# A change to a kernel

A Trainium2 kernel in raw Bass. Each change is traced through the code before it is run; then its result is given, and at the end why.

## The inputs

From the reference program:

~~~python
D_MODEL = 1024
BATCH = 1
SEQ = 4096
DEPTH = 1
DEC_BATCH = 8
DEC_SEQ = 1
PAST_LEN = 1024
PAGE_SIZE = 128
HEAD_DIM = 64
N_FOX_HEADS = 6
W_FOX = N_FOX_HEADS * HEAD_DIM
SSM_GROUP = 16
N_SSM_GROUPS = 24
W_SSM = N_SSM_GROUPS * SSM_GROUP
SSM_STATE = 64
N_MEM_HEADS = 4
W_MEM = N_MEM_HEADS * HEAD_DIM
N_MEM = 256
W_MIX = W_FOX + W_SSM + W_MEM
IN_SIZES = (W_FOX, W_FOX, W_FOX, N_FOX_HEADS, W_FOX, W_SSM, W_SSM, W_MEM, W_MEM)
D_IN = sum(IN_SIZES)
Q_BLOCK = 128
RMS_EPS = 1e-6
POOL_NUM = 5
POOL_DEN = 4
DT_MIN = 1e-3
DT_MAX = 1e-1
FORGET_BIAS_INIT = 2.0
kernel_name = 'hymba_fox_s5_memory_decoder_step'
~~~

The reference program's inputs, by name, type and shape:

~~~text
x_prompt: float32 [1, 4096, 1024]
x_sample: float32 [8, 1, 1024]
mem_prompt: float32 [1, 256, 1024]
cache_k: float32 [1, 80, 128, 6, 64]
cache_v: float32 [1, 80, 128, 6, 64]
cache_logf: float32 [1, 80, 128, 6]
state_ssm: float32 [1, 8, 24, 64, 2]
cache_mem_k: float32 [1, 8, 256, 4, 64]
cache_mem_v: float32 [1, 8, 256, 4, 64]
page_table: int32 [8, 8]
g_norm: float32 [1, 1024]
w_in: float32 [1, 1024, 2822]
b_f: float32 [1, 6]
lam_re: float32 [1, 24, 64]
lam_im: float32 [1, 24, 64]
log_dt: float32 [1, 24]
b_re: float32 [1, 24, 64, 16]
b_im: float32 [1, 24, 64, 16]
c_re: float32 [1, 24, 16, 64]
c_im: float32 [1, 24, 16, 64]
d_skip: float32 [1, 24, 16]
w_glu: float32 [1, 384, 384]
b_glu: float32 [1, 384]
g_mem: float32 [1, 1024]
w_mem_kv: float32 [1, 1024, 512]
w_out: float32 [1, 1024, 1024]
g_final: float32 [1024]
~~~

## The kernel

This version passes the check below. Parts that the changes do not touch are left out, as marked.

~~~python
from contextlib import ExitStack
import concourse.bass as bass
from concourse import mybir
F32 = mybir.dt.float32
F32R = mybir.dt.float32r
BF16 = mybir.dt.bfloat16
I32 = mybir.dt.int32
ALU = mybir.AluOpType
ACT = mybir.ActivationFunctionType
AX = mybir.AxisListType
P = 128
D = 1024
T = 4096
HD = 64
NF, WF = 6, 384
# ... lines 16 to 27 left out
def at(per, i, n):
    return per * (i + 1) + n
# ... lines 30 to 71 left out
class SsmConstants:
    NTG, NRG = 2, 4
# ... lines 74 to 258 left out
    def turn_tables(self, c, g0):
        M, A_, S_ = ALU.mult, ALU.add, ALU.subtract
        pool, tt, done, m_ = self.pool, self.tt, self.done, self.NTG
        gs = slice(g0, g0 + m_)
        uc, us = self.uc[:, gs], self.us[:, gs]
        pool.wait_ge(self.stored, 16 * self.n_stored)
        gp = self.part[:, 0:m_ * O_R].rearrange("p (g w) -> p g w", w=O_R)
        tmp = self.tmp[:, 0:m_ * NCH // 2].rearrange("p (g w) -> p g w", g=m_)
# ... lines 267 to 269 left out
        for j in range(self.ND):
            m = 1 << j
            sh = [P, m_, m]
# ... lines 273 to 281 left out
    def state_tables(self, c, g0):
        M, A_, S_ = ALU.mult, ALU.add, ALU.subtract
        pool, tt, done, m_ = self.pool, self.tt, self.done, self.NRG
        gs = slice(g0, g0 + m_)
# ... lines 286 to 290 left out
        sc = [P, m_, GC]
        b16 = self.tmp[:, 0:m_ * GC].rearrange("p (g c) -> p g c", c=GC)
# ... lines 293 to 318 left out
def project_prompt(nc, c, x_prompt, w_in, g_norm, k_out, v_out, ssm_c, a, o, past):
    TB = 512
# ... lines 321 to 705 left out
                        act.wait_ge(f_stored[slot], at(FPER, tb, 16 * (fm // FS)))
                        out, r0 = fstage[:, slot, :], m * P
                        if name == "u":
                            act.activation(out.rearrange("p (t n) -> p t n", n=NCB), bank[:].rearrange("p (n t) -> p t n", t=STEP),
                                           ACT.Copy).then_inc(evac_done, 1)
                            act.wait_ge(evac_done, at(NO, tb, n + 1))
                            act.dma_start(c.u_ft[r0:r0 + P, :, bass.ds(tb * NCB, NCB)], out.rearrange("p (t n) -> p t n", n=NCB)
                                          ).then_inc(f_stored[slot], 16)
                        else:
                            dram, row, scale = dest[name]
                            act.activation(out, bank[:], ACT.Silu if scale is None else ACT.Copy,
                                           scale=1.0 if scale is None else scale).then_inc(evac_done, 1)
                            act.wait_ge(evac_done, at(NO, tb, n + 1))
                            act.dma_start(dram[row + r0:row + r0 + P, bass.ds(tb * TB, TB)], out).then_inc(f_stored[slot], 16)
                        fm += 1
                    if n in turn_after and not last:
                        high(tb + 1, 1 - j, turn_after[n])
                    if last and m == (0 if si else 1):
                        act.wait_ge(sx_proj, si + 1)
                        if si:
                            act.wait_ge(sx_sum, 2 * si)
                        for r in range(SXQ):
                            act.activation(zq[:, r, 0:w], c.bank[si % 2][32 * r:32 * r + 8, 0:w], ACT.Copy).then_inc(sx_evac, 1)
                        act.wait_ge(sx_sum, 2 * (si + 1))
                        if name == "v":
                            act.activation(c.flogit[0:8, T // P, :], zst[:, si % 2, WF:WF + NF], ACT.Copy).then_inc(f_new, 1)
                        act.dma_start(c.zs[:, c0:c0 + w], zst[:, si % 2, 0:w]).then_inc(z_stored[si % 2], 16)
                        if name in z_out:
                            act.dma_start(z_out[name].rearrange("l b o h d -> (l b o) (h d)"), zst[:, si % 2, 0:WF]
                                          ).then_inc(z_stored[si % 2], 16)
                    if last and n + 1 == seg_end[NSEG - 3]:
                        act.wait_ge(f_dve, 3)
                        act.activation(fez, fza, ACT.Exp).then_inc(f_act, 1)
                        act.wait_ge(f_act, 1)
                        act.activation(fsp, fez, ACT.Ln, bias=1.0).then_inc(f_act, 1)
            blocks(act, body)
            for j in range(2):
                act.wait_ge(z_stored[j], z_at[NSEG - 2 + j])
            for sem_ in f_stored:
                act.wait_ge(sem_, at(FPER, NTB, 0))
            for sem_ in t_stored:
                act.wait_ge(sem_, at(TPER, NTB, 0))
def fox_prompt(nc, c, k_out, v_out):
    NB = T // 512
    NT = T // P
    KG = 4
    NG = NT // KG
    LASTB = NB - 1
    QS = 4
    SB, XB, NPRE, TB, OB, DB = 2, 2, 3, 5, 6, 7
    PS = 2 * KG
    HQ = 256
    k_h = k_out.rearrange("l o (t p) h d -> (l o h) p t d", p=P)
    v_h = v_out.rearrange("l o (g t p) h d -> (l o h) g p t d", p=P, t=KG)
    q_h = c.q_t.rearrange("(h d) t -> h d t", d=HD)
    g_h = c.gate_t.rearrange("(h d) t -> h d t", d=HD)
    m_h = c.mix_t.rearrange("(h d) t -> h d t", d=HD)
    c_h = c.negc_rows.rearrange("h (o t) -> h o t", o=1)
    pre = [(b, r, ch, 512 if ch < b else (r + 1) * P) for b in range(NB) for r in range(4) for ch in range(b + 1)]
    pre_end = [4 * (b + 1) * (b + 2) // 2 for b in range(NB)]
    NPR = len(pre)
    steps = [(b, r) for b in range(NB) for r in range(b + 1)]
    NST = len(steps)
    NMN = KG * NST
    begins = [steps.index((b, 0)) for b in range(NB)]
    ends = [steps.index((b, b)) for b in range(NB)]
    def q_from(s, i):
        b, r = steps[s]
        return i * P if r == b else 0
    COUNTS = {s: n for s, n in zip(range(1, 26), (5, 5, 6) + (5,) * 4 + (5, 5, 5, 5, 4) + (5, 5, 5, 5, 4, 4) + (5, 5, 5, 5, 4, 4, 4))}
    NEXT = {30: 4, 31: 4, 32: 4, 33: 5, 34: 5, 35: 2}
    first, at_ = {}, pre_end[2]
    for st_, n_ in COUNTS.items():
        first[st_] = (0, at_, at_ + n_)
        at_ += n_
    assert at_ == NPR
    at_ = 0
    for st_, n_ in NEXT.items():
        first[st_] = (1, at_, at_ + n_)
        at_ += n_
# ... lines 786 to 799 stand in the diff
        for kind_, ahead_, m_, bank_ in uses:
            if turn_ == 0:
                k_, at_head, m2 = latest[bank_]
                held[kind_, m_] = (k_, at_head - ahead_, m2)
            latest[bank_] = (kind_, turn_ + ahead_, m_)
    ROWS_MID = {4: 3, 8: 4, 13: 5, 19: 6, 26: 7}
    ROWS_END = {31: 0, 33: 1, 35: 2}
    SPLIT = {2: (0, 4), 6: (0, 5), 9: (0, 6), 14: (0, 7), 18: (1, 0), 24: (1, 1), 29: (1, 2)}
    TURN = {29 + g: g for g in range(6)}
    FOLD = {(ends[b] + 3) % NST: b for b in range(NB)}
    FINISH = {(ends[b] + 4) % NST: b for b in range(NB)}
    COPY = {(ends[b] + 2) % NST: b for b in range(NB)}
    GS = 4
    groups = [list(range(begins[b] + r, min(begins[b] + r + GS, ends[b] + 1))) for b in range(NB) for r in range(0, b + 1, GS)]
    NGR = len(groups)
    group_of = {st: n for n, g_ in enumerate(groups) for st in g_}
    last_group = [group_of[ends[b]] for b in range(NB)]
    TOTAL = {(g_[-1] + 2) % NST: n for n, g_ in enumerate(groups)}
    NPS = 12
    with ExitStack() as s:
        def sb(name, shape, dt=F32):
            return s.enter_context(nc.sbuf_tensor(name, shape, dt))
        def sem(name):
            return nc.alloc_semaphore(name)
        q2 = sb("q2", [P, 2, 512])
        qhi = sb("qhi", [P, QS, 512], F32R)
        qlo = sb("qlo", [HD + 2, QS, 512], F32R)
        qone = sb("qone", [HD + 2, QS, 512], F32R)
        ktok = sb("ktok", [P, NT, HD])
        khl = sb("khl", [P, NT, 2, HD])
        kst = sb("kst", [P, T], F32R)
        kone = sb("kone", [HD + 2, T], F32R)
        v = sb("v_tok", [P, NT, HD])
        gate = sb("gate_a", [P, NB, HQ])
        ncol = sb("ncol", [P, NT])
        p = sb("p", [P, PS, 512])
        pm = sb("pm", [P, 2, 4, NB])
        nm = sb("nm", [P, 2, 4])
        mrow = sb("mrow", [4, QS, P], F32R)
        ps = sb("p_pairs", [P, NPS, 512])
        osb, dsb = sb("o_parts", [P, 2, 512]), sb("d_parts", [P, 512])
        zero, sel, halves = sb("zero_w", [P, HD]), sb("sel_w", [P, HD]), sb("halves_w", [P, HD])
        rec = sb("rec", [P, HQ])
        on = sb("on", [P, HQ])
        og = sb("og", [P, 2, HQ])
        q_in = [sem("q_in0"), sem("q_in1")]
        g_in = [sem(f"g_in{b}") for b in range(NB)]
        k_in, ones_set, w_set = sem("k_in"), sem("ones_set"), sem("w_set")
        c_in, ncol_set, k_part, q_part = sem("c_in"), sem("ncol_set"), sem("k_part"), sem("q_part")
        PIECES = (0, 1, 3, NG)
        qone_set, k_first_in = sem("qone_set"), [sem(f"k_first_in{i}") for i in range(3)]
        v_in = [sem(f"v_in{g}") for g in range(NG)]
        q_ready, khl_done, ktr, kst_done, kone_done = (sem(n) for n in ("q_ready", "khl_done", "ktr", "kst_done", "kone_done"))
        pre_s, pre_max, nm_done, nm_tr, mrow_done = (sem(n) for n in ("pre_s", "pre_max", "nm_done", "nm_tr", "mrow_done"))
        m_in = [sem(f"m_in{j}") for j in range(QS)]
        sc, ex, pv = sem("scores"), sem("exp_done"), sem("pv_done")
        paired, totaled = sem("paired"), sem("totaled")
        o_copied, d_copied, folded = sem("o_copied"), sem("d_copied"), sem("folded")
        s_turn = sem("store_turn")
        o_rec, o_norm, o_gated = sem("o_rec"), sem("o_norm"), sem("o_gated")
        o_stored = [sem("o_stored0"), sem("o_stored1")]
        block = s.enter_context(nc.Block())
        def heads(engine, body):
            for h in range(NF):
                body(h, h == 0, h == NF - 1)
        @block.sync
        def _(sp):
            def load_q(h, b):
                sp.dma_start(q2[0:HD, b % 2, :], q_h[h, :, 512 * b:512 * (b + 1)]).then_inc(q_in[b % 2], 16)
                sp.dma_start(q2[HD:P, b % 2, :], q_h[h, :, 512 * b:512 * (b + 1)]).then_inc(q_in[b % 2], 16)
                for r in range(2):
                    t0 = 512 * b + HQ * r
                    sp.dma_start(gate[HD * r:HD * (r + 1), b, :], g_h[h, :, t0:t0 + HQ]).then_inc(g_in[b], 16)
            def load_q_after(h, b, nh, nb):
                sp.wait_ge(q_ready, 3 * (NB * h + b + 1))
                load_q(nh, nb)
            def load_c(h):
                if not (isinstance(h, int) and h == 0):
                    sp.wait_ge(pre_s, NPR * h)
                sp.dma_start(kone[HD + 1:HD + 2, :].bitcast(F32), c_h[h]).then_inc(c_in, 16)
            def load_v(h, g):
                sp.dma_start(v[:, KG * g:KG * (g + 1), :], v_h[h, g]).then_inc(v_in[g], 16)
            def m_row(h, b):
                sp.wait_ge(mrow_done, NB * h + b + 1)
                sp.dma_start(qlo[HD:HD + 1, b % QS, :].bitcast(F32), mrow[:, b % QS, :].bitcast(F32)).then_inc(m_in[b % QS], 16)
            def store(h, b, n):
                sp.wait_ge(o_gated, NB * h + n + 1)
# ... lines 887 to 891 left out
            def body(h, is_first, last):
                for st in range(NST):
# ... lines 894 to 912 left out
                        if b == LASTB:
                            if not is_first:
                                store(h, b, -1)
                        else:
                            store(h, b, b)
                    if not last and st == begins[LASTB] - 1:
                        load_c(h + 1)
                    if not last and st > begins[LASTB] + 1:
                        g = st - 1 - begins[LASTB]
                        sp.wait_ge(pv, at(NMN, h, KG * st - KG))
                        load_v(h + 1, g - 1)
                if not last:
                    sp.wait_ge(pv, at(NMN, h + 1, -KG))
                    load_v(h + 1, NG - 2)
                    m_row(h + 1, ROWS_END[NST - 1])
            def load_k_piece(i):
                t0, t1 = KG * PIECES[i], KG * PIECES[i + 1]
                sp.dma_start(ktok[:, t0:t1, :], k_h[0, :, t0:t1]).then_inc(k_first_in[i], 16)
            load_k_piece(0)
            load_q(0, 0)
            load_k_piece(1)
            load_c(0)
            load_q(0, 1)
            load_k_piece(2)
            for g in range(NG):
                load_v(0, g)
            load_q_after(0, 0, 0, 2)
            m_row(0, 0)
            load_q_after(0, 1, 0, 3)
            m_row(0, 1)
            m_row(0, 2)
            load_q_after(0, 2, 0, 4)
            load_q_after(0, 3, 0, 5)
            heads(sp, body)
            store(NF, LASTB, -1)
            for j in range(2):
                sp.wait_ge(o_stored[j], at(32 * NB // 2, NF, 0))
        @block.gpsimd
        def _(pool):
            pool.memset(kone[HD:HD + 1, :].bitcast(F32), 1.0).then_inc(ones_set, 1)
            pool.wait_ge(ones_set, 1)
            pool.tensor_copy(ncol[:], c.negc[:, 0, :]).then_inc(ncol_set, 1)
            pool.wait_ge(ncol_set, 1)
            pool.memset(zero[:], 0.0).then_inc(w_set, 1)
            pool.memset(sel[:], 0.0).then_inc(w_set, 1)
            pool.wait_ge(w_set, 2)
            for g in range(4):
                pool.memset(sel[32 * g:32 * g + 1, :], 1.0).then_inc(w_set, 1)
                pool.wait_ge(w_set, 3 + g)
            for r in range(2):
                pool.tensor_copy(halves[HD * r:HD * (r + 1), :], c.ident[HD * r:HD * (r + 1), HD * r:HD * (r + 1)]).then_inc(w_set, 1)
                pool.wait_ge(w_set, 7 + r)
        @block.vector
        def _(dve):
            dve.sem_inc(pre_max, 2 * NPR)
            dve.sem_inc(o_norm, NB)
            dve.sem_inc(paired, 2 * NST)
            for j in range(2):
                dve.sem_inc(o_stored[j], 32 * NB // 2)
            def split_k(h):
                dve.wait_ge(k_in, 16 * h)
                dve.tensor_copy(khl[:, :, 0, :].bitcast(F32R), ktok[:]).then_inc(khl_done, 1)
                dve.wait_ge(khl_done, 2 * h + 1)
                dve.tensor_tensor(khl[:, :, 1, :].bitcast(F32R), ktok[:], khl[:, :, 0, :], ALU.subtract).then_inc(khl_done, 1)
            def split_q(h, b):
                n, d = 3 * (NB * h + b), b % QS
                dve.wait_ge(q_in[b % 2], 32 * (NB // 2 * h + b // 2 + 1))
                dve.tensor_copy(qhi[:, d, :], q2[:, b % 2, :]).then_inc(q_ready, 1)
                dve.wait_ge(q_ready, n + 1)
                dve.tensor_copy(qone[0:HD, d, :], qhi[0:HD, d, :].bitcast(F32)).then_inc(q_ready, 1)
                dve.tensor_tensor(qlo[0:HD, d, :], q2[0:HD, b % 2, :], qhi[0:HD, d, :].bitcast(F32), ALU.subtract).then_inc(q_ready, 1)
            def k_one(h, g):
                dve.wait_ge(kst_done, NG * h + g + 1)
                dve.tensor_copy(ncol[:, KG * g:KG * (g + 1)], c.negc[:, h, KG * g:KG * (g + 1)]).then_inc(kone_done, 1)
                dve.tensor_copy(kone[0:HD, 512 * g:512 * (g + 1)], kst[0:HD, 512 * g:512 * (g + 1)].bitcast(F32)
                                ).then_inc(kone_done, 1)
            def maxima(h, n0, n1):
                for n in range(n0, n1):
                    b, r, ch, w = pre[n]
# ... lines 992 to 998 stand in the diff
                        dve.tensor_reduce(nm[:, b % 2, :], pm[:, b % 2, :, 0:b + 1], AX.X, ALU.max, negate=True
                                          ).then_inc(nm_done, 1)
            def row(h, b):
                dve.wait_ge(nm_tr, NB * h + b + 1)
                dve.tensor_copy(mrow[:, b % QS, :], c.bank[TB][0:4, 0:P]).then_inc(mrow_done, 1)
            def normalize(h, b):
                dve.wait_ge(folded, NB * h + b + 1)
                dve.reciprocal(rec[:], c.bank[TB][:, HQ:2 * HQ]).then_inc(o_rec, 1)
                dve.wait_ge(o_rec, NB * h + b + 1)
                dve.tensor_tensor(on[:], c.bank[TB][:, 0:HQ], rec[:], ALU.mult).then_inc(o_norm, 1)
            def gated(h, b, bb):
                dve.wait_ge(o_norm, at(NB, h, b + 1))
                dve.wait_ge(g_in[bb], 32 * (h + (1 if b >= 0 else 0)))
                dve.wait_ge(o_stored[bb % 2], at(32 * NB // 2, h, 32 * (b // 2)))
                dve.tensor_tensor(og[:, bb % 2, :], on[:], gate[:, bb, :], ALU.mult).then_inc(o_gated, 1)
            def pairs(h, st):
                used = group_of[st - NPS // 2] if st >= NPS // 2 else group_of[st - NPS // 2 + NST] - NGR
                for i in range(2):
                    n = KG * st + 2 * i
                    q0, q1 = q_from(st, 2 * i), q_from(st, 2 * i + 1)
                    out = ps[:, (2 * st + i) % NPS, :]
                    dve.wait_ge(ex, at(NMN, h, n + 2))
                    dve.wait_ge(totaled, at(4 * NGR, h, 4 * (used + 1)))
                    if q1 > q0:
                        dve.tensor_copy(out[:, q0:q1], p[:, n % PS, q0:q1])
                    dve.tensor_tensor(out[:, q1:512], p[:, n % PS, q1:512], p[:, (n + 1) % PS, q1:512], ALU.add).then_inc(paired, 1)
            def body(h, is_first, last):
                for st in range(NST):
                    if st == 0 and not is_first:
                        dve.wait_ge(sc, NMN * h)
                        split_q(h, 3)
                    b = FINISH.get(st)
                    if b == LASTB:
                        b = None if is_first else -1
                    if b is not None:
                        normalize(h, b)
                    ahead, n0, n1 = first.get(st, (0, 0, 0))
                    if last and ahead:
                        n1 = n0
                    head_ = h + ahead
                    maxima(head_, n0, min(n0 + 1, n1))
                    if b is not None:
                        gated(h, b, b % NB)
                    maxima(head_, n0 + 1, n1)
                    if st or not is_first:
                        pairs(h, st - 1)
                    if st in ROWS_MID:
                        row(h, ROWS_MID[st])
                    if st in SPLIT and not (last and SPLIT[st][0]):
                        up, qb = SPLIT[st]
                        dve.wait_ge(sc, NMN * h + KG * (ends[(qb - QS) % NB] + 1))
                        split_q(h + up, qb)
                    if not last:
                        if st == 27:
                            split_k(h + 1)
                        if st in TURN:
                            k_one(h + 1, TURN[st])
                        if st == NST - 1:
                            k_one(h + 1, NG - 2)
                            k_one(h + 1, NG - 1)
                        if st in ROWS_END:
                            row(h + 1, ROWS_END[st])
            def split_k_piece(i):
                t0, t1 = KG * PIECES[i], KG * PIECES[i + 1]
                dve.wait_ge(k_first_in[i], 16)
                dve.tensor_copy(khl[:, t0:t1, 0, :].bitcast(F32R), ktok[:, t0:t1]).then_inc(k_part, 1)
                dve.wait_ge(k_part, 2 * i + 1)
                ins = dve.tensor_tensor(khl[:, t0:t1, 1, :].bitcast(F32R), ktok[:, t0:t1], khl[:, t0:t1, 0, :], ALU.subtract)
                ins.then_inc(k_part, 1)
                if i + 2 == len(PIECES):
                    dve.wait_ge(k_part, 2 * i + 2)
                    dve.sem_inc(khl_done, 2)
            def low_q(b):
                dve.wait_ge(q_part, 2 * (b + 1))
                dve.tensor_tensor(qlo[0:HD, b, :], q2[0:HD, b % 2, :], qhi[0:HD, b, :].bitcast(F32), ALU.subtract).then_inc(q_ready, 3)
            dve.memset(qone[HD:HD + 2, :, :].bitcast(F32), 1.0).then_inc(qone_set, 1)
            dve.wait_ge(qone_set, 1)
            dve.memset(qone[HD:HD + 1, :, :].bitcast(F32), 0.0).then_inc(qone_set, 1)
            split_k_piece(0)
            low_q(0)
            split_k_piece(1)
            maxima(0, 0, pre_end[0])
            low_q(1)
            maxima(0, pre_end[0], pre_end[0] + 4)
            row(0, 0)
            split_k_piece(2)
            maxima(0, pre_end[0] + 4, pre_end[1])
            low_q(2)
            maxima(0, pre_end[1], pre_end[1] + 4)
            row(0, 1)
            maxima(0, pre_end[1] + 4, pre_end[2])
# ... lines 1090 to 1096 left out
        def _(act):
# ... lines 1098 to 1103 left out
            def copy_sums(h, b, st):
                act.wait_ge(pv, at(NMN, h, KG * (st - 1)))
# ... lines 1106 to 1108 left out
            def copy_totals(h, b):
                act.wait_ge(totaled, at(4 * NGR, h, 4 * (last_group[b] + 1) if b >= 0 else 0))
                if not (isinstance(h, int) and h == 0 and b == 0):
                    act.wait_ge(folded, NB * h + b)
                act.activation(dsb[:], c.bank[DB][:], ACT.Copy).then_inc(d_copied, 1)
            def body(h, is_first, last):
                for st, (b, r) in enumerate(steps):
                    for i in range(KG):
                        n = KG * st + i
                        if i == 0 and r == 0:
                            act.wait_ge(kone_done, 2 * (NG * h + b + 1))
                        if i == 0:
                            act.wait_ge(pv, at(NMN, h, KG * (st - 1)))
                            act.wait_ge(paired, at(2 * NST, h, 2 * (st - 1)))
                        act.wait_ge(sc, NMN * h + n + 1)
                        q0 = q_from(st, i)
                        act.activation(p[:, n % PS, q0:512], c.bank[score_bank[n]][:, q0:512], ACT.Exp,
                                       bias=ncol[:, KG * r + i:KG * r + i + 1]).then_inc(ex, 1)
                        if i == 1 and st in COPY:
                            if COPY[st] < LASTB:
                                copy_sums(h, COPY[st], st)
                            elif not is_first:
                                copy_sums(h, -1, st)
                        if i == 1 and st in FOLD:
                            if FOLD[st] < LASTB:
                                copy_totals(h, FOLD[st])
                            elif not is_first:
                                copy_totals(h, -1)
                        if i == 1 and st == NST - 1 and not last:
                            k_turned(h + 1, NG - 2)
                    if not last and st in TURN:
                        k_turned(h + 1, TURN[st])
                if not last:
                    k_turned(h + 1, NG - 1)
            def high_q(b):
                act.wait_ge(q_in[b % 2], 32 * (b // 2 + 1))
                act.activation(qhi[:, b, :], q2[:, b % 2, :], ACT.Copy).then_inc(q_part, 1)
                act.wait_ge(q_part, 2 * b + 1)
                if b == 0:
                    act.wait_ge(qone_set, 2)
                act.activation(qone[0:HD, b, :], qhi[0:HD, b, :].bitcast(F32), ACT.Copy).then_inc(q_part, 1)
            def k_first(g):
                src = c.bank[OB + g % 2]
                act.wait_ge(ktr, g + 1)
                act.activation(kst[:, 512 * g:512 * (g + 1)], src[:], ACT.Copy).then_inc(kst_done, 1)
                act.activation(kone[0:HD, 512 * g:512 * (g + 1)], src[0:HD, :], ACT.Copy).then_inc(kone_done, 2)
            high_q(0)
            k_first(0)
            high_q(1)
            k_first(1)
            k_first(2)
            high_q(2)
            k_first(3)
            high_q(3)
            for g in range(4, NG):
                k_first(g)
            act.wait_ge(ncol_set, 1)
            heads(act, body)
            copy_sums(NF, -1, 1)
            copy_totals(NF, -1)
        @block.tensor
        def _(pe):
            pe.sem_inc(pv, NMN)
            pe.sem_inc(totaled, 4 * NGR)
            def bank_t_free(h, use):
                kind, n = use
                if kind == "rows":
                    pe.wait_ge(mrow_done, NB * h + n + 1)
                elif kind == "keys":
                    pe.wait_ge(kst_done, NG * h + n + 1)
                else:
                    pe.wait_ge(o_norm, at(NB, h, n + 1))
            def turn_k(h, g):
                pe.wait_ge(khl_done, 2 * (h + 1))
                for t in range(KG):
                    tr = pe.transpose(c.bank[TB][:, t * P:(t + 1) * P],
                                      khl[:, KG * g + t, :, :].rearrange("p a d -> p (a d)"), c.ident[:])
                tr.then_inc(ktr, 1)
            def maxima_to_rows(h, b):
                pe.wait_ge(nm_done, NB * h + b + 1)
                pe.transpose(c.bank[TB][0:4, 0:P], nm[:, b % 2, :], c.ident[:]).then_inc(nm_tr, 1)
            def bank_free(h, kind, n):
                was, dh, m = held[kind, n]
                if was == "score":
# ... lines 1193 to 1208 stand in the diff
                        mm = pe.matmul(bank[:, w - P:w], c.identb[:], c.mask_qk[:], start=False, stop=True,
                                       skip_group_check=True)
                    mm.then_inc(pre_s, 1)
            def sums(h, st):
                b, r = steps[st]
                n0 = KG * st
                if r == 0:
                    pe.wait_ge(o_copied, at(NB, h, b))
                if r == b:
                    pe.wait_ge(v_in[b], 16 * (h + (1 if st >= 0 else 0)))
                for i in range(KG):
                    pe.wait_ge(ex, at(NMN, h, n0 + i + 1))
                    q0 = q_from(st, i)
                    half = i % 2
                    rows = slice(HD * half, HD * (half + 1))
                    pe.matmul(c.bank[OB][rows, q0:512], v[:, KG * r + i, :], p[:, (n0 + i) % PS, q0:512],
                              start=(r == 0 and q0 == 0), stop=(r == b and i >= 2), skip_group_check=True).then_inc(pv, 1)
                    if b == 0 and i == 0:
                        pe.matmul(c.bank[OB][HD:P, :], zero[:], p[:, n0 % PS, :], start=True, stop=False, skip_group_check=True)
            def totals(h, gr):
                of_ = groups[gr]
                b, r = steps[of_[0]]
                shift = 0 if gr >= 0 else NST
                if r == 0:
                    pe.wait_ge(d_copied, at(NB, h, b if gr >= 0 else b - NB))
                pe.wait_ge(paired, at(2 * NST, h, 2 * (of_[-1] - shift + 1)))
                tiles = [(st - shift, i) for st in of_ for i in range(2)]
                if b < 2:
                    for k in range(1, 4):
                        pe.matmul(c.bank[DB][32 * k:32 * (k + 1), :], zero[:, 0:32], ps[:, 2 * tiles[0][0] % NPS, :], start=True, stop=False,
                                  skip_group_check=True, tile_position=(0, 32 * k))
                for k, (st, i) in enumerate(tiles):
                    q0, row = q_from(st, 2 * i), 32 * (k % 4)
                    mm = pe.matmul(c.bank[DB][row:row + 32, q0:512], c.ones[:, 0:32], ps[:, (2 * st + i) % NPS, q0:512],
                                   start=(r == 0 and k < 4 and (k == 0 or b >= 2)), stop=True, skip_group_check=True,
                                   tile_position=(0, row))
                mm.then_inc(totaled, 4)
            def fold(h, b):
                pe.wait_ge(o_copied, at(NB, h, b + 1))
                pe.wait_ge(d_copied, at(NB, h, b + 1))
                for w, x, t0 in ((halves, osb[:, b % 2], 0), (sel, dsb, HQ)):
                    for r in range(2):
                        mm = pe.matmul(c.bank[TB][HD * r:HD * (r + 1), t0:t0 + HQ], w[:], x[:, HQ * r:HQ * (r + 1)],
                                       start=True, stop=True, skip_group_check=True)
                mm.then_inc(folded, 1)
            def body(h, is_first, last):
                use = (h, ("rows", 2))
                for st, (b, r) in enumerate(steps):
                    if r == 0:
                        pe.wait_ge(m_in[b % QS], 16 * (NB // QS * h + b // QS + 1))
                    ahead, n0, n1 = first.get(st, (0, 0, 0))
                    if last and ahead:
                        n1 = n0
                    cut = cuts(n0, n1)
                    for i in range(KG):
                        n, j = KG * st + i, KG * r + i
                        q0 = q_from(st, i)
                        bank = c.bank[score_bank[n]]
                        bank_free(h, "score", n)
                        pe.matmul(bank[:, q0:512], kst[:, j * P:(j + 1) * P], qhi[:, b % QS, q0:512], start=True, stop=False)
                        mm = pe.matmul(bank[:, q0:512], kone[0:HD + 1, j * P:(j + 1) * P], qlo[0:HD + 1, b % QS, q0:512],
                                       start=False, stop=True)
                        if r == b:
                            mm = pe.matmul(bank[:, q0:q0 + P], c.identb[:], c.mask_kq[:], start=False, stop=True,
                                           skip_group_check=True)
                        mm.then_inc(sc, 1)
                        first_pass(h + ahead, cut[i], cut[i + 1])
                        if i == 0 and st == NST - 1 and not last:
                            bank_t_free(*use)
                            turn_k(h + 1, NG - 2)
                            use = (h + 1, ("keys", NG - 2))
                    if st in ROWS_MID:
                        bank_t_free(*use)
                        maxima_to_rows(h, ROWS_MID[st])
                        use = (h, ("rows", ROWS_MID[st]))
                    if not last and (st in TURN or st == NST - 1):
                        g = TURN.get(st, NG - 1)
                        bank_t_free(*use)
                        turn_k(h + 1, g)
                        use = (h + 1, ("keys", g))
                    if st or not is_first:
                        sums(h, st - 1)
                    if st in TOTAL and (groups[TOTAL[st]][-1] < st or not is_first):
                        totals(h, TOTAL[st] - (0 if groups[TOTAL[st]][-1] < st else NGR))
                    if st in FOLD and (FOLD[st] < LASTB or not is_first):
                        fb = FOLD[st] if FOLD[st] < LASTB else -1
                        bank_t_free(*use)
                        fold(h, fb)
                        use = (h, ("fold", fb))
                    if not last and st in ROWS_END:
                        bank_t_free(*use)
                        maxima_to_rows(h + 1, ROWS_END[st])
                        use = (h + 1, ("rows", ROWS_END[st]))
            def turn_first(g):
                pe.wait_ge(k_part, 2 * min(i for i in range(1, len(PIECES)) if g < PIECES[i]))
                if g >= 2:
                    pe.wait_ge(kone_done, 2 * (g - 1))
                for t in range(KG):
                    tr = pe.transpose(c.bank[OB + g % 2][:, t * P:(t + 1) * P],
                                      khl[:, KG * g + t, :, :].rearrange("p a d -> p (a d)"), c.ident[:])
                tr.then_inc(ktr, 1)
# ... lines 1310 to 1327 stand in the diff
            pe.wait_ge(w_set, 8)
            pe.wait_ge(kone_done, 2 * NG)
            heads(pe, body)
            sums(NF, -1)
            totals(NF, -1)
            pe.wait_ge(o_norm, at(NB, NF, -1))
            fold(NF, -1)
def memory_prompt(nc, c, mem, g_mem, w_kv, mk_out, mv_out):
    NB = T // 512
    MT = NMEM // P
    NHP = NM // 2
    with ExitStack() as s:
        def sb(name, shape, dt=F32):
            return s.enter_context(nc.sbuf_tensor(name, shape, dt))
        def sem(name):
            return s.enter_context(nc.semaphore(name))
        x = sb("mem_x", [P, MT, D])
        w = sb("mem_w", [P, KD, 2 * WM])
        gm = sb("mem_g", [P, KD])
        xt = sb("mem_xt", [P, KD, NMEM])
        junk = sb("mem_junk", [P, D], BF16)
        ss, rin, rstd = sb("mem_ss", [P, MT]), sb("mem_rin", [P, MT]), sb("mem_rstd", [P, MT])
        kv = sb("mem_kv", [P, MT, 2 * WM])
        kt = sb("mem_kt", [P, 2, NMEM])
        q = sb("mem_q", [P, 2, 2, 512])
        gate = sb("mem_gate", [P, 2, NHP, 512])
        nmax, tot, rtot = sb("mem_nmax", [P, 2, NM]), sb("mem_tot", [P, 2, NM]), sb("mem_rtot", [P, 2, NM])
        p = sb("mem_p", [P, 2, NM, NMEM])
        pn = sb("mem_pn", [P, 2, NM, NMEM])
        pt = sb("mem_pt", [P, 2, NM, MT, 512])
        og = sb("mem_og", [P, 2, NHP, 512])
        loaded, step, powed, pe1 = sem("mem_loaded"), sem("mem_step"), sem("mem_powed"), sem("mem_pe")
        q_in = [sem("mem_q_in0"), sem("mem_q_in1")]
        s_done, max_done, exp_done, norm_done, tr_done, pt_done = (
            sem(n) for n in ("mem_s", "mem_max", "mem_exp", "mem_norm", "mem_tr", "mem_ptd"))
        r_done, o_done, og_done = sem("mem_r"), sem("mem_o"), sem("mem_ogd")
        o_stored = [sem("mem_st0"), sem("mem_st1")]
        kv_stored, turn = sem("mem_kv_stored"), sem("mem_turn")
        block = s.enter_context(nc.Block())
        NT = 4
        q_v = c.qm_t.rearrange("(a p) (b t) -> b p a t", p=P, t=512)
        g_v = c.gate_t[WF + WS:D].rearrange("(a p) (b t) -> b p a t", p=P, t=512)
        m_v = c.mix_t[WF + WS:D].rearrange("(a p) (b t) -> b p a t", p=P, t=512)
        @block.sync
        def _(sp):
            with nc.allow_non_contiguous_dma(reason="1024 gains"):
                sp.dma_start(gm[:], g_mem.rearrange("o (k p) -> p (o k)", p=P)).then_inc(loaded, 16)
            sp.dma_start(x[:], mem.rearrange("o (t p) d -> p (o t) d", p=P)).then_inc(loaded, 16)
            sp.dma_start(w[:], w_kv.rearrange("o (k p) n -> p (o k) n", p=P)).then_inc(loaded, 16)
            def load(i, j):
                sp.dma_start(q[:, j], q_v[2 * i + j]).then_inc(q_in[j], 16)
                sp.dma_start(gate[:, j], g_v[2 * i + j]).then_inc(q_in[j], 16)
            def store(i, j):
                sp.wait_ge(og_done, at(2 * NHP, i, NHP * (j + 1)))
                sp.sem_inc(turn, 1)
                sp.dma_start(m_v[2 * i + j], og[:, j]).then_inc(o_stored[j], 16)
            load(0, 0)
            load(0, 1)
            with sp.Fori(0, NB // 2 - 1) as i:
                for j in range(2):
                    store(i, j)
                    load(i + 1, j)
            for j in range(2):
                store(NB // 2 - 1, j)
        @block.gpsimd
        def _(pool):
            pool.wait_ge(step, MT + 1)
            pool.tensor_tensor(rstd[:], rin[:], c.minus_half[:, 0:MT], ALU.pow).then_inc(powed, 1)
        @block.vector
        def _(dve):
            dve.sem_inc(og_done, 2 * NHP)
            dve.sem_inc(pt_done, 4 * NT)
            dve.sem_inc(norm_done, 2 * NT * NM)
            dve.wait_ge(loaded, 48)
            for t in range(MT):
                dve.tensor_tensor_reduce(junk[:], x[:, t, :], x[:, t, :], 1.0, 0.0, ALU.mult, ALU.add,
                                         ss[:, t:t + 1]).then_inc(step, 1)
                dve.wait_ge(step, t + 1)
            dve.tensor_scalar(rin[:], ss[:], 1.0 / D, EPS, ALU.mult, ALU.add).then_inc(step, 1)
# ... lines 1407 to 1418 left out
            def prepare(i, j, t):
                n = 4 * j + t
                for a in range(2):
                    dve.wait_ge(s_done, 16 * i + 2 * n + a + 1)
                    dve.tensor_reduce(nmax[:, t % 2, a:NM:2],
                                      c.bank[2 * (t % 2) + a][:].rearrange("p (h k) -> p h k", h=2), AX.X, ALU.max,
# ... lines 1425 to 1541 left out
class Past:
    CP = 4
# ... lines 1544 to 1569 left out
    def load_keys(self, nc, sp, a, c, i, buf):
        ck = a["cache_k"].rearrange("o n p h d -> (o n) p (h d)")
        k, q = self.keys(buf, i)
        b, n0 = i // self.chunks, self.CP * (i % self.chunks)
        sp.dma_start(q, c.zs[b, CQ:CQ + WF].partition_broadcast(P)).then_inc(self.k_in[i % 2], 16)
        for n in range(self.CP):
            at_ = b * self.npg + n0 + n
            page = sp.value_load(self.pages[0:1, at_:at_ + 1], min_val=0, max_val=a["cache_v"].shape[1] - 1)
            sp.dma_start(k[:, n, :], ck[page]).then_inc(self.k_in[i % 2], 16)
    def scores(self, dve, i, buf):
        k, q = self.keys(buf, i)
        b, n0 = i // self.chunks, self.CP * (i % self.chunks)
# ... lines 1582 to 1584 left out
        dve.tensor_reduce(self.qk[:, b, n0:n0 + self.CP], k.rearrange("p n (h d) -> p n h d", d=HD), AX.X, ALU.add
# ... lines 1586 to 1818 left out
def sample_attend(nc, c, a, past):
# ... lines 1820 to 1824 left out
    with ExitStack() as s:
# ... lines 1826 to 1885 left out
        def _(dve):
# ... lines 1887 to 1895 left out
            done(dve.tensor_reduce(new[:, 0, :], qk[:].rearrange("b (h d) -> b h d", d=HD), AX.X, A_))
# ... lines 1897 to 1913 left out
            done(dve.tensor_reduce(mx[:, 0:BH].rearrange("p (b h) -> p b h", h=NF), sc[:].rearrange("p b n h -> p b h n"), AX.X, ALU.max))
            dve.wait_ge(m_in, 32)
            for t in range(NMT):
                done(dve.tensor_tensor(prod[:], mk[:, :, t, :], mq[:], M))
                done(dve.tensor_reduce(ms[:, :, t, :], prod[:].rearrange("p b (h d) -> p b h d", d=HD), AX.X, A_))
            done(dve.tensor_reduce(mx[:, BH:].rearrange("p (b h) -> p b h", h=NM), ms[:].rearrange("p b t h -> p b h t"), AX.X, ALU.max))
# ... lines 1920 to 1929 left out
            done(dve.tensor_reduce(part[:, 0:BH].rearrange("p (b h) -> p b h", h=NF), sc[:].rearrange("p b n h -> p b h n"), AX.X, A_))
            done(dve.tensor_reduce(part[:, BH:].rearrange("p (b h) -> p b h", h=NM), ms[:].rearrange("p b t h -> p b h t"), AX.X, A_))
# ... lines 1932 to 1995 left out
def mix_out(nc, c, a, y_prompt, y_sample):
    NB, TB = T // 256, 256
# ... lines 1998 to 2270 left out
        c.bank = [s.enter_context(nc.psum_tensor(f"bank{i}", [P, 512], F32)) for i in range(8)]
# ... lines 2272 to 2295 left out
def kernel(**inputs):
# ... lines 2297 to 2301 left out
    for name in INS:
        x = np.ascontiguousarray(inputs[name])
        arrays[f"in_{name}"] = x
        a[name] = nc.dram_tensor(f"in_{name}", x.shape, mybir.dt.from_np(x.dtype), kind="ExternalInput").ap()
    for name, shape in OUTS:
        o[name] = nc.dram_tensor(f"out_{name}", shape, F32, kind="ExternalOutput").ap()
# ... lines 2308 to 2310 left out
~~~

## The check

Each version is built for the chip and then run in the instruction-level simulator with its race detector on. The run must end, and the outputs must be finite and agree with the reference within bounds. A version can fail by a data race, a semaphore race, a deadlock, NaN or inf, wrong values, a read of memory that it has not written, or a refusal by the build. The simulator fills memory that was never written with NaN and refuses most reads of bytes that still belong to an earlier tile. The race detector takes semaphore waits and drains, with what follows from them, as order. Queue order serves between TensorE's matmuls and transposes, except in the row-tile case below; on another engine it does not order a compute instruction's write after an earlier compute instruction's read, whatever the distance. It also counts as data races, when nothing orders them, two engines on one PSUM bank and 32-partition quadrant, reads included; two matmuls from different row tiles of one tiling mode into one bank and quadrant; and two Pool instructions in which different Q7 cores both read or both write the same 16 partitions, the cores being counted from each operand's start partition. A wait on an engine's compute instruction covers its earlier compute instructions. Most reads of SBUF or PSUM bytes last written under another tensor's name are refused, padding included.

## Change 1, to the kernel above

~~~diff
--- before.py
+++ after.py
@@ -786,14 +786,18 @@
     assert at_ == pre_end[2]
     def cuts(n0, n1):
         return [n0 + (n1 - n0) * i // KG for i in range(KG + 1)]
-    score_bank = [XB - SB + i if st_ not in first else XB - SB + (KG * st_ + i) % SB for st_ in range(NST) for i in range(KG)]
+    NXB = SB + NPRE
+    score_bank, first_bank = {}, {}
     uses = []
     for st_ in range(NST):
         ahead_, n0_, n1_ = first.get(st_, (0, 0, 0))
         cut_ = cuts(n0_, n1_)
         for i in range(KG):
-            uses.append(("score", 0, KG * st_ + i, score_bank[KG * st_ + i]))
-            uses += [("first", ahead_, m_, XB + m_ % NPRE) for m_ in range(cut_[i], cut_[i + 1])]
+            score_bank[KG * st_ + i] = len(uses) % NXB
+            uses.append(("score", 0, KG * st_ + i, len(uses) % NXB))
+            for m_ in range(cut_[i], cut_[i + 1]):
+                first_bank[m_] = len(uses) % NXB
+                uses.append(("first", ahead_, m_, len(uses) % NXB))
     held = {}
     latest = {}
     for turn_ in (-1, 0):
@@ -992,7 +996,7 @@
                     dve.wait_ge(pre_s, NPR * h + n + 1)
                     if r == 0 and ch == 0 and not (isinstance(h, int) and NB * h + b < 2):
                         dve.wait_ge(nm_done, NB * h + b - 1)
-                    dve.tensor_reduce(pm[:, b % 2, r, ch:ch + 1], c.bank[XB + n % NPRE][:, 0:w], AX.X, ALU.max
+                    dve.tensor_reduce(pm[:, b % 2, r, ch:ch + 1], c.bank[first_bank[n]][:, 0:w], AX.X, ALU.max
                                       ).then_inc(pre_max, 1)
                     if n + 1 == pre_end[b]:
                         dve.wait_ge(pre_max, at(NPR, h + 1, n + 1))
@@ -1193,16 +1197,19 @@
                     pe.wait_ge(ex, at(NMN, h + dh, m + 1))
                 else:
                     pe.wait_ge(pre_max, at(NPR, h + dh + 1, m + 1))
-            def first_pass(h, n0, n1):
+            def first_pass(h, n0, n1, alone=False):
                 for n in range(n0, n1):
                     b, r, ch, w = pre[n]
                     if r == 0 and ch == 0:
                         pe.wait_ge(q_ready, 3 * (NB * h + b + 1))
                         pe.wait_ge(kone_done, 2 * (NG * h + b + 1))
                         pe.wait_ge(c_in, 16 * (h + 1))
-                    bank_free(h, "first", n)
+                    if alone:
+                        pe.wait_ge(pre_max, at(NPR, 1, max([m + 1 for m in range(n) if first_bank[m] == first_bank[n]], default=0)))
+                    else:
+                        bank_free(h, "first", n)
                     q = slice(r * P, (r + 1) * P)
-                    bank = c.bank[XB + n % NPRE]
+                    bank = c.bank[first_bank[n]]
                     mm = pe.matmul(bank[:, 0:w], qone[:, b % QS, q], kone[:, 512 * ch:512 * ch + w],
                                    start=True, stop=True)
                     if ch == b:
@@ -1310,18 +1317,18 @@
             turn_first(0)
             pe.wait_ge(ones_set, 1)
             pe.wait_ge(qone_set, 2)
-            first_pass(0, 0, pre_end[0])
+            first_pass(0, 0, pre_end[0], True)
             turn_first(1)
             turn_first(2)
-            first_pass(0, pre_end[0], pre_end[0] + 4)
+            first_pass(0, pre_end[0], pre_end[0] + 4, True)
             maxima_to_rows(0, 0)
-            first_pass(0, pre_end[0] + 4, pre_end[1])
+            first_pass(0, pre_end[0] + 4, pre_end[1], True)
             turn_first(3)
-            first_pass(0, pre_end[1], pre_end[1] + 4)
+            first_pass(0, pre_end[1], pre_end[1] + 4, True)
             pe.wait_ge(mrow_done, 1)
             maxima_to_rows(0, 1)
             for g in range(4, NG):
-                first_pass(0, pre_end[1] + 2 * g - 4, pre_end[1] + 2 * g - 2)
+                first_pass(0, pre_end[1] + 2 * g - 4, pre_end[1] + 2 * g - 2, True)
                 turn_first(g)
             pe.wait_ge(mrow_done, 2)
             maxima_to_rows(0, 2)
~~~

### Trace

1. The hunks, in order.
 - Hunk 1: `NXB = SB + NPRE` = 5. `score_bank` and a new `first_bank` become dicts filled round-robin from `len(uses) % NXB`, over PSUM banks 0 to 4. `uses` feeds `held`.
 - Hunk 2: the DVE `tensor_reduce` in `maxima` reads `c.bank[first_bank[n]]`.
 - Hunk 3: `first_pass` gains `alone`. With it, the wait is on `pre_max` for the latest earlier pass in the same bank. Without it, `bank_free` is used. The matmul bank is `first_bank[n]`.
 - Hunk 4: the prologue calls of `first_pass` pass `True`.

2. Coverage of the dicts. NB = 8, so NPR = 4·36 = 144, NST = 36, NMN = 144, `pre_end[2]` = 24. `COUNTS` sums to 16+20+24+28+32 = 120 and runs m from 24 to 143. `NEXT` sums to 4+4+4+5+5+2 = 24 and runs m from 0 to 23 with ahead = 1. Every m in 0..143 and every score 0..143 gets a bank. `uses` has 288 entries. Banks 0..4 stay clear of TB = 5, OB = 6, DB = 7. No key is missing.

3. Writer and reader agree on the bank: PE writes `c.bank[first_bank[n]]` and DVE reads the same after `pre_s`. ACT reads `c.bank[score_bank[n]]` after `sc`, and PE writes that bank. Width `w` is unchanged. Closed.

4. Prologue waits. `pre_max` starts at 2·NPR = 288 through `dve.sem_inc(pre_max, 2 * NPR)`. The alone wait is at(144, 1, m+1) = 288 + m + 1, exactly the count after pass m of head 0. With default 0 it is 288, met by the initial increment. Passes run 0..3, 4..7, 8..11, 12..15, then 16+2(g−4) for g = 4..7, ending at 23. They are in order, so the maximum m is the last holder of the bank. The base is right.

5. Can the prologue stall itself? In a step with four passes the order is s f s f s f s f, so passes are two uses apart and the same bank returns after five passes. In a step with five, the last two are adjacent, and positions such as 3 and 8 share a bank, which is pass n−3. No pass waits on anything nearer than n−3, which is also the distance of the old `n % NPRE` rotation. DVE reaches `maxima` for n−3 through `split_k_piece` and `low_q`, in the same order as before. Closed.

6. Entry to head 0: does score 0 overwrite a bank that DVE is still reading from the prologue? `held` gives score 0 (bank 0) the holder use 285, a score of the previous head, so its `ex` wait names a head that never ran. However, before `heads(pe, body)` PE runs `maxima_to_rows(0, 2)`, which waits `nm_done` ≥ 3. The third `nm_done` comes from the reduce that follows `dve.wait_ge(pre_max, at(NPR, h + 1, n + 1))` with n+1 = 24, so all 24 prologue reads are complete. That wait closes it.

7. A middle trip, head h, a step with five passes. Count uses 0..8 within the step: s0 f0 s1 f1 s2 f2 s3 f3 f4.
 - s3 (use 6) waits on f0 (use 1), which is `pre_max`.
 - f3 (use 7) waits on s1 (use 2), which is `ex`.
 - f4 (use 8) waits on f1.
 DVE's `maxima` for this step comes after its work for step st−1: `pairs(h, st - 2)`, any `row`, `split_q` and `k_one`. Their PE inputs are issued by the end of PE step st−1. ACT's exponentials need `pv` and `paired` for step st−2, also earlier. No cycle appears for heads that do run these passes.

8. Wrap between heads. Step 35 is uses 282..287: s140, s141, f22, s142, s143, f23. Step 0 of the next head has banks 0..3. Score 2 takes bank 2, held by f23. Its record is ("first", −1+1, 23), so dh = 0 and the wait is at(144, h+1, 24) = 288 + 144h + 24. This is reached by the passes done ahead for head h. Closed.

9. The last head, h = 5. Both PE and DVE have `if last and ahead: n1 = n0`, so in steps 30 to 35 no pass is issued and no maximum is taken. Does any score there still wait on one of those skipped passes? Step 0 has 4 uses, steps 1..25 have 100 + 120 = 220, and steps 26..29 have 16. Step 30 therefore begins at use 240, with four passes:
 - 240 s120, bank 0; 241 f0, bank 1
 - 242 s121, bank 2; 243 f1, bank 3
 - 244 s122, bank 4; 245 f2, bank 0
 - 246 s123, bank 1; 247 f3, bank 2

10. The holders. s120 looks back to use 235, s121 to 237 and s122 to 239. These lie in the score-only steps 28 and 29 (uses 232..239), so all three wait on `ex`. s123 looks back to use 241, f0, recorded as `latest[1] = ("first", 0 + 1, 0)`. Hence `held["score", 123] = ("first", 1, 0)`.

11. `bank_free(5, "score", 123)` takes the else branch: `pe.wait_ge(pre_max, at(NPR, h + dh + 1, m + 1))` = at(144, 7, 1) = 144·8 + 1 = 1153. The total of `pre_max` is 288 initially plus 6·144 = 864 maxima for heads 0..5, which is 1152. The next increment would be the first maximum of a seventh head, which `last` skips on DVE. The body of `bank_free` is printed whole and has no test for the last head. `held` is one table used by every head.

12. Did the earlier version have this wait? Its scores in steps of `first` used banks 0 and 1 only, by `(KG * st_ + i) % SB`. In steps 30 to 35 their holders were scores. Passes with ahead = 1 were held against only by later passes, or by step 0 of the next head. The new rotation is what creates a score waiting on dh = 1.

13. Could left-out lines supply the missing increment? Lines 1090 to 1096 and 1098 to 1103 are not printed. The printed count already makes 288 + 144h + m + 1 the meaning of each wait, so an extra increment would loosen every one of them. Nothing printed adds one.

14. Consequence: PE stops at s123 of head 5. `sc` stays below its value for that score, ACT waits on it, DVE waits on `folded` in `normalize`, and the stores wait in turn. The block never ends.

15. Weighing. The bank contents are ordered in every place traced: the prologue by the alone wait, entry to head 0 by `nm_done`, steady state by `held`. No data race was found to come first. The stop at 1153 against 1152 is certain on every schedule. The forecast is a hang in the last head of the prompt attention.

Verdict before the run: it deadlocks (chance of passing: 3 in 100).

### Result

The version deadlocked.

~~~text
DeadlockException: Deadlock detected!
simulate(): machine quiescent with 28 timeline(s) still parked — deadlock:
  The program has branches, so an instruction said to be still to come may never run.
  Core 0: PE is stuck at I-23699 (Matmult, kernel.py:1275): pre_max (Sem180) is 1152 and must be >= 1153. Everything found on this core that adds to it has run; DVE I-13051 (TensorRedu
~~~

## Trying a fix

Steps 9 to 11 found this: the PE `Matmult` is stuck with `pre_max` at 1152, needing 1153, the `at(144, 7, 1)` of score 123 in head 5. The message is cut after DVE's `TensorRedu`. The last head needs holders computed without its skipped passes.

~~~diff
--- before.py
+++ after.py
@@ -799,6 +799,6 @@
                 first_bank[m_] = len(uses) % NXB
                 uses.append(("first", ahead_, m_, len(uses) % NXB))
-    held = {}
-    latest = {}
+    held, held_last = {}, {}
+    latest, latest_last = {}, {}
     for turn_ in (-1, 0):
         for kind_, ahead_, m_, bank_ in uses:
@@ -806,5 +806,9 @@
                 k_, at_head, m2 = latest[bank_]
                 held[kind_, m_] = (k_, at_head - ahead_, m2)
+                if not ahead_:
+                    held_last[kind_, m_] = latest_last[bank_]
             latest[bank_] = (kind_, turn_ + ahead_, m_)
+            if turn_ < 0 or not ahead_:
+                latest_last[bank_] = (kind_, turn_ + ahead_, m_)
     ROWS_MID = {4: 3, 8: 4, 13: 5, 19: 6, 26: 7}
     ROWS_END = {31: 0, 33: 1, 35: 2}
@@ -1194,4 +1198,6 @@
             def bank_free(h, kind, n):
                 was, dh, m = held[kind, n]
+                if h == NF - 1:
+                    was, dh, m = held_last.get((kind, n), held[kind, n])
                 if was == "score":
                     pe.wait_ge(ex, at(NMN, h + dh, m + 1))
~~~

Score 123 of head 5 now waits on `ex` for score 116, the last use of bank 1 that really ran. Passes for head 5 issued ahead by head 4 have no key in `held_last`, so they keep `held`. Waits before step 30 stay equal, and the later ones name only scores that ran. The remaining risk is a race or a fault in the tail that the deadlock hid. Chance of passing: 90 in 100.

The patched version passed the check.

The run confirms that the last head now finishes and that no race or second fault shows in the simulator; the patched version was not run on a chip. The patch cures the fault. It keeps the five-bank rotation, adds no wait, and still orders each score of the last head after the bank's previous real use. It gives up nothing of the change. The printed code shows no other place to mend.

## Why change 1 failed

The rule comes from the code: a wait may count only increments that will run. `if last and ahead: n1 = n0` drops the ahead passes on both engines, so they cannot hold a bank in the last head. Before the change, the scores of steps 30 to 35 kept to banks 0 and 1, apart from those passes. A chip would hang too: the Trainium skill, in Debugging Trainium Hangs, names unsatisfiable semaphore waits as a usual cause.

The trace in hindsight. The forecast of a hang was right, and steps 9 to 11 decided it. The doubt in step 13 over the left-out lines is settled: the message finds every increment of the semaphore spent at the total that step 11 counted. The order argued in steps 5 to 8 for the prologue and the other heads agrees with the run reaching the last head, and with the patched version, which keeps that rotation and passes. No second fault showed.

To carry over. When PSUM banks are put in one rotation shared by two kinds of work, work out the wait for the last head separately: a slot's recorded holder may be a pass for the next head that is skipped there, so compare the awaited count with the total of increments.
